# A change to a kernel

A Trainium2 kernel in raw Bass. Each change is traced through the code before it is run; then its result is given, and at the end why.

## The inputs

From the reference program:

~~~python
D_MODEL = 1024
BATCH = 1
SEQ = 512
DEPTH = 2
N_MIXERS = 2
EPS = 1e-6
LRU_WIDTH = 1280
LRU_BLOCKS = 10
LRU_BLOCK_W = LRU_WIDTH // LRU_BLOCKS
LRU_CONV = 4
LRU_C = 8.0
N_HEADS = 16
HEAD_DIM = 64
N_KV = 4
GROUP = N_HEADS // N_KV
N_BRANCH = 3
CMP_BLOCK = 32
CMP_STRIDE = 16
CMP_HIDDEN = 256
SEL_BLOCK = 64
N_SELECT = 8
WINDOW = 512
Q_BLOCK = 64
FORCED_BONUS = 1e4
NEG = -1e30
Q_COLS = N_HEADS * HEAD_DIM
KV_COLS = 2 * N_KV * HEAD_DIM
NSA_IN = Q_COLS + N_BRANCH * KV_COLS + N_BRANCH * N_HEADS
D_FF = 3072
FFN_CONV = 3
GRID_W = 64
Q_BLOCK_2 = 128
N_BRANCHES = 4
BRANCH_WIDTH = 256
A_Q_HEADS = 4
A_KV_HEADS = 2
A_HEAD_DIM = 64
ROPE_THETA = 10000.0
SSM_HEADS = 4
SSM_HEAD_DIM = 64
SSM_GROUPS = 2
SSM_STATE = 128
SSM_CONV = 5
SSM_CHUNK = 128
DIFF_HEADS = 4
DIFF_QK_DIM = 32
DIFF_V_DIM = 64
REL_BUCKETS = 32
REL_MAX_DIST = 128
SGU_GROUPS = 4
SGU_GROUP_DIM = 64
SGU_CHUNK = 128
N_EXPERTS = 16
EC_CAPACITY = 2
D_FF_EXPERT = 1024
PLE_DIM = 256
IN_WIDTH = sum(IN_SIZES)
def setup_inputs(seed=0):
    out = dict(first_inputs(seed))
    for name, value in second_inputs(seed + 1).items():
        if name != "x":
            out[name + "_2"] = value
    return out
def setup_inputs(seed=0):
    import zlib
    import numpy as np
    out = dict(_drawn_inputs(seed))
    spreads = {}
    factors = {'nsa_cmp_b1': 4.101,
     'g_qnorm_2': 8.0,
     'g_knorm_2': 8.0,
     'conv_b_2': 2.722,
     'd_skip_2': 4.017,
     'lambda_q2_2': 3.868,
     'lambda_k2_2': 5.006,
     'g_sgu_2': 2.762,
     'b_spatial_2': 2.82,
     'g_ple_2': 4.461}
    for name, (base, spread) in spreads.items():
        noise = np.random.default_rng([zlib.crc32(name.encode()), seed]).standard_normal(out[name].shape)
        drawn = base * np.exp(spread * noise) if base else spread * noise
        out[name] = __import__('jax').numpy.asarray(drawn.astype(out[name].dtype))
    for name, factor in factors.items():
        out[name] = (out[name] * factor).astype(out[name].dtype)
    return out
~~~

## The kernel

This version passes the check below. Parts that the changes do not touch are left out, as marked.

~~~python
from contextlib import ExitStack, contextmanager
import numpy as np
import concourse.bass as bass
from concourse import mybir
F32 = mybir.dt.float32
U32 = mybir.dt.uint32
F32R = mybir.dt.float32r
ALU = mybir.AluOpType
ACT = mybir.ActivationFunctionType
X = mybir.AxisListType.X
P = 128
TOK = 512
TT = TOK // P
# ... lines 14 to 22 left out
FF_N = FF // P
# ... lines 24 to 61 left out
def const_tables():
    p = np.arange(P)[:, None]
    eye = np.eye(P)
    tables = {
        "ident": eye,
# ... lines 67 to 100 left out
    for name, a in tables.items():
# ... lines 102 to 121 left out
        self.before = []
class Steps:
# ... lines 124 to 128 left out
    def wait(self):
        self.eng.wait_ge(self.sem, self.n if self.trip is None else self.trip + self.n)
# ... lines 131 to 142 left out
def build(nc, io):
# ... lines 144 to 167 left out
    PS = whole.enter_context(nc.psum_tensor("PS", [P, 8, TOK], F32))
    def par(name, i=0, n=1):
        at, _ = pcol[name]
        return PAR[:, bass.ds(at + i, n)]
    def cst(name, a=0, n=None):
        at, w = ccol[name]
        n = w - a if n is None else n
        return CST[:, at + a:at + a + n]
# ... lines 176 to 183 left out
    def bank(b, a=0, n=TOK):
        return PS[:, b, a:a + n]
# ... lines 186 to 211 left out
        last.update(block=None, sems=sems, stack=stack)
# ... lines 213 to 248 left out
    def prefetch(sp, w, upto=None):
        for j in range(len(w.before), w.slots if upto is None else upto):
# ... lines 251 to 287 left out
    def spread_tokens(pe, s, b):
        pe.wait_ge(s["inverse"], 1)
        for t in range(TT):
            mm = nc.tensor.matmul(bank(b, t * P, P), R4[:, t:t + 1].to_broadcast([P, P]), cst("ident"), start=True, stop=True)
# ... lines 292 to 310 left out
        add = lambda a, b: nc.vector.tensor_tensor(squares[a], squares[a], squares[b], ALU.add).then_inc(s[paired], 1)
# ... lines 312 to 321 left out
    def defer_inverse(dve, s, before, between, mean=None):
# ... lines 323 to 342 left out
    def split_weights(pool, s, w, high, used, width=None):
        width = w.width if width is None else width
# ... lines 345 to 359 left out
    def weight_high(act, s, w, u, j, trip, high, used, width=None):
        width = w.width if width is None else width
# ... lines 362 to 365 left out
    def weight_low(dve, s, w, u, j, high, width=None):
        width = w.width if width is None else width
# ... lines 368 to 377 left out
    def keep_busy(b, n):
        for _ in range(n):
            nc.tensor.matmul(bank(b, 0, P), cst("ident"), cst("ident"), start=True, stop=True)
# ... lines 381 to 399 left out
    class Output:
        def __init__(self, s, w, src, src_ready, high, x_high):
            self.s, self.w, self.src, self.src_ready, self.high, self.x_high = s, w, src, src_ready, high, x_high
        def act(self, u, i=None, j=None):
            s, w = self.s, self.w
            i, j = (u // w.slots, u % w.slots) if i is None else (i, j)
# ... lines 406 to 425 left out
        def dve(self, u, i=None, j=None):
            s, w = self.s, self.w
            i, j = (u // w.slots, u % w.slots) if i is None else (i, j)
# ... lines 429 to 433 left out
        def pe(self, u, i=None, j=None, banks=range(KD), bank_free=None):
            s, w = self.s, self.w
            i, j = (u // w.slots, u % w.slots) if i is None else (i, j)
# ... lines 437 to 508 left out
    def recurrent():
        with stage("x0 x1 x2 x3 par1 par2 const1 const2 multiplied gates x_copied conv root2 gated dve_step" + NORM
# ... lines 511 to 619 left out
            def _(act):
# ... lines 621 to 645 left out
                def sigmoids(n):
# ... lines 647 to 650 left out
                    nc.scalar.activation(RG[j], bank(4 + j), ACT.Sigmoid, bias=par("gb0", n)).then_inc(s["r_i"], 1)
                    nc.scalar.activation(IG[j], bank(6 + j), ACT.Sigmoid, bias=par("gb1", n)).then_inc(s["r_i"], 1)
# ... lines 653 to 811 left out
    def ffn(l, following, prev):
# ... lines 813 to 818 left out
        with stage("used a_scaled conv gelu gated dve_step padded" + DEFER + OUT) as (block, s):
# ... lines 820 to 858 left out
            def _(act):
# ... lines 860 to 869 left out
                def unit(i, j, ahead=2):
# ... lines 871 to 876 left out
                    nc.scalar.activation(CV[j], CV[j], ACT.Gelu_apprx_tanh,
                                         bias=par("ffn_cb", l * FF_N + n)).then_inc(s["gelu"], 1)
# ... lines 879 to 893 left out
                for m in range(KD):
                    prev.add(m)
                defer_dve(dve, s, column("ffn_g", l * KD), XH, XL)
                for j in range(2):
                    v.memset(AB[j][:, 0:FF_K - 1], 0.0).then_inc(s["padded"], 1)
                defer_sums(dve, s, SQ)
                defer_inverse(dve, s, lambda: low(2, 2), lambda: low(3, 3))
                dve.wait_ge(s["padded"], 2)
                def unit(i, j, ahead=True):
                    n = i * 2 + j
                    cw = lambda k: par("ffn_cw", (l * FF_N + n) * FF_K + k)
                    dve.wait_ge(s["used"], 2 * n + 1)
                    v.tensor_tensor(AB[j][:, FF_K - 1:], bank(j), R, ALU.mult).then_inc(s["a_scaled"], 1)
                    dve.wait_ge(s["a_scaled"], n + 1)
                    step(v.tensor_scalar(CV[j], AB[j][:, 0:TOK], cw(0), None, ALU.mult))
                    step(v.scalar_tensor_tensor(out=CV[j], in0=AB[j][:, 1:1 + TOK], scalar=cw(1), in1=CV[j],
                                                op0=ALU.mult, op1=ALU.add))
                    v.scalar_tensor_tensor(out=CV[j], in0=AB[j][:, 2:2 + TOK], scalar=cw(2), in1=CV[j],
                                           op0=ALU.mult, op1=ALU.add).then_inc(s["conv"], 1)
                    if ahead:
                        low(2 * n + 4, 2 * j)
                    else:
                        out.dve(j)
                    dve.wait_ge(s["gelu"], n + 1)
                    step(v.tensor_tensor(CV[j], CV[j], R, ALU.mult))
                    dve.wait_ge(s["used"], 2 * n + 2)
                    v.tensor_tensor(arc(n), CV[j], bank(2 + j), ALU.mult).then_inc(s["gated"], 1)
                    if ahead:
                        low(2 * n + 5, 2 * j + 1)
                with step.loop(0, FF_N // 2 - 1, 2 * 3) as i:
                    for j in range(2):
                        unit(i, j)
                for j in range(2):
                    unit(FF_N // 2 - 1, j, False)
                out.rest(dve, out.dve, 2)
        return out
    nsa_in = Weights(io["nsa_in"], 0, 4, D)
    ATT = " scored maxed exped weighed turned copied summed_v"
    SB = [wk(2 * b, 2).rearrange("p (m n) -> p m n", m=2) for b in range(3)]
    PT = [wk(6 + 2 * b, 2).rearrange("p (m n) -> p m n", m=2) for b in range(2)]
    NM, RS, RC, CO = ([SM[:, at + 2 * b:at + 2 * b + 2] for b in range(3)]
                      for at in (480, 488, 496, 504))
    class Item:
        def __init__(self, scores, bias, weigh, values, outs, scale=None):
            self.scores, self.bias, self.weigh, self.values, self.outs = scores, bias, weigh, values, outs
            self.scale = scale
    def shifted(items, n):
        return sum(1 if x.bias is None else 2 for x in items[0:n + 1])
    def att_pe(pe, s, items, then, before, lead):
        def score(n):
            if n >= 2:
                if items[n - 2].bias is None:
                    pe.wait_ge(s["exped"], 2 * (n - 1))
                else:
                    pe.wait_ge(s["maxed"], shifted(items, n - 2))
            for m, (q, k) in enumerate(items[n].scores):
                mm = nc.tensor.matmul(bank(2 * (n % 2) + m), q, k, start=True, stop=True)
            mm.then_inc(s["scored"], 1)
        def turn(n):
            pe.wait_ge(s["weighed"], sum(len(x.values) for x in items[0:n + 1]))
            if n:
                pe.wait_ge(s["copied"], n)
            for m in range(len(items[n].values)):
                for kb in range(TT):
                    mm = nc.tensor.transpose(bank(6 + m, kb * P, P), SB[n % 3][:, m, kb * P:(kb + 1) * P], cst("ident"))
            mm.then_inc(s["turned"], 1)
        def values(n):
            x = items[n]
            pe.wait_ge(s["copied"], n + 1)
            before(n)
            for kb in range(TT):
                for m, out in enumerate(x.outs):
                    mm = nc.tensor.matmul(out, x.values[m][kb], PT[n % 2][:, m, kb * P:kb * P + P],
                                          start=(kb == 0), stop=(kb == TT - 1))
            mm.then_inc(s["summed_v"], 1)
        lead(score)
        for n in range(len(items)):
            if n + 2 < len(items):
                score(n + 2)
            turn(n)
# ... lines 974 to 979 stand in the diff
            act.wait_ge(s["maxed"], shifted(items, n))
            if items[n].bias is None and n >= 3:
                act.wait_ge(s["turned"], n - 2)
            for m in range(2):
                buf = SB[n % 3][:, m]
                if items[n].bias is None:
                    ins = nc.scalar.activation(buf, bank(2 * (n % 2) + m), ACT.Exp, bias=NM[n % 3][:, m:m + 1],
                                               scale=items[n].scale[:, m:m + 1], accum_out=RS[n % 3][:, m:m + 1])
                else:
                    ins = nc.scalar.activation(buf, buf, ACT.Exp, bias=NM[n % 3][:, m:m + 1], scale=-1.0,
                                               accum_out=RS[n % 3][:, m:m + 1])
                ins.then_inc(s["exped"], 1)
        def copy(n):
            act.wait_ge(s["turned"], n + 1)
            if n >= 2:
                act.wait_ge(s["summed_v"], n - 1)
            maps = len(items[n].values)
            nc.scalar.activation(PT[n % 2][:, 0:maps], PS[:, 6:6 + maps], ACT.Copy).then_inc(s["copied"], 1)
        exps(0)
        for n in range(len(items)):
            if n + 1 < len(items):
                exps(n + 1)
            copy(n)
            then(n)
    def att_dve(dve, s, step, items, then, lead):
        def shift(n):
            dve.wait_ge(s["scored"], n + 1)
            if items[n].bias is None:
                step(nc.vector.tensor_reduce(NM[n % 3], PS[:, 2 * (n % 2):2 * (n % 2) + 2], X, ALU.max, negate=True))
                nc.vector.tensor_tensor(NM[n % 3], NM[n % 3], items[n].scale, ALU.mult).then_inc(s["maxed"], 1)
                return
            if n >= 3:
                dve.wait_ge(s["turned"], n - 2)
            for m in range(2):
                nc.vector.tensor_tensor_reduce(SB[n % 3][:, m], bank(2 * (n % 2) + m), items[n].bias, 1.0, 3e38,
                                               ALU.add, ALU.min, NM[n % 3][:, m:m + 1]).then_inc(s["maxed"], 1)
        lead(shift)
        for n in range(len(items)):
            if n and n + 1 < len(items):
                shift(n + 1)
            dve.wait_ge(s["exped"], 2 * (n + 1))
            step(nc.vector.reciprocal(RC[n % 3], RS[n % 3]))
            for ins in items[n].weigh(step, SB[n % 3], RC[n % 3], CO[n % 3]):
                ins.then_inc(s["weighed"], 1)
            then(n)
    nsa_v = Weights(io["nsa_v"], 4, 4, D)
    nsa_w1 = Weights(io["nsa_w1"], 0, 4, D)
    nsa_out = Weights(io["nsa_out"], 4, 4, D)
    ROWS = KV * N_CMP
    BLK = [x[:, 0:CMP // 2 * ROWS].rearrange("p (l q h c) -> p l q h c", l=CMP // 2, q=2, h=2) for x in (wk(16, 4), wk(0, 4))]
    def block_part(v, n):
        h, q, a, odd = n // 8, n // 4 % 2, n // 2 % 2, n % 2
        rows = slice(64 * q, 64 * q + 64)
        src = ar(8 + 2 * v + h)[rows].rearrange("p (c l o) -> p o l c", l=STRIDE // 2, o=2)
        at, _ = pcol["cmp_pos"]
        first = at + v * CMP + a * STRIDE
        pos = PAR[rows, first + odd:first + STRIDE:2].unsqueeze(2).to_broadcast([64, STRIDE // 2, N_CMP])
        return nc.vector.tensor_tensor(BLK[v][64 * odd:64 * odd + 64, a * 8:a * 8 + 8, q, h, :],
                                       src[:, odd, :, a:a + N_CMP], pos, ALU.add)
    VT = ar(16, 4).rearrange("p (t c) -> p t c", t=TT)
    GT = SM[:, 0:TT * 48].rearrange("p (t c) -> p t c", t=TT)
    WG = wk(10)[:, 0:KD * 48]
    W2 = wk(11)
    WH = [extra(6, 2), extra(8, 2)]
    XH, XL = [wk(k) for k in range(KD)], [HT[:, k] for k in range(KD)]
    SQ, R = [ar(8 + k) for k in range(KD)], wk(9)
    FEAT = [wk(12 + b) for b in range(2)]
    GATES = wk(14)[0:48]
    WGH = wk(15)[:, 0:KD * 48]
    def sparse_project(prev):
        with stage("in_proj free v_feat v_turned g_w g_high g_low g_in g_feat g_turned w2 v_out gates gates_seen k_blocks" + DEFER) as (block, s):
            def at(u):
                return (nsa_in, u % 4, u // 4) if u < 16 else (nsa_v, u - 16, 0)
            @block.sync
            def _(sp):
                for j in range(4):
                    prev.slot_free(sp, 4 + j)
                    prefetch(sp, nsa_v, j + 1)
                sp.dma_start(WG, io["nsa_gate"]).then_inc(s["g_w"], 16)
                sp.dma_start(W2, io["nsa_w2"]).then_inc(s["w2"], 16)
# ... lines 1060 to 1065 left out
            def _(pe):
                def turn_values(u):
# ... lines 1068 to 1070 left out
                    for t in range(TT):
                        mm = nc.tensor.transpose(bank(4 + u % 2, t * P, P), FEAT[u % 2][:, t * P:(t + 1) * P], cst("ident"))
# ... lines 1073 to 1092 left out
                for t in range(TT):
                    mm = nc.tensor.transpose(bank(7, t * 48, 48), GATES[:, t * P:(t + 1) * P], cst("ident")[0:48, 0:48])
# ... lines 1095 to 1166 left out
    with stage("used blocks hidden turned act_in padded k_in v_in k_out v_out hot rows rows_out rows_stored gain") as (block, s):
# ... lines 1168 to 1195 left out
        def _(pe):
# ... lines 1197 to 1208 left out
            for v in range(2):
                pe.wait_ge(s["hidden"], v + 1)
                for h in range(2):
                    mm = nc.tensor.transpose(bank(4 + 2 * v + h, 0, ROWS), HBLK[v][:, h * P:(h + 1) * P],
                                             cst("ident")[0:ROWS, 0:ROWS])
# ... lines 1214 to 1232 left out
        def _(act):
# ... lines 1234 to 1237 left out
            for v in range(2):
                act.wait_ge(s["turned"], v + 1)
                for h in range(2):
                    nc.scalar.activation(HID[:, v, h].rearrange("p q g c -> p (q g) c")[:, :, 0:N_CMP],
                                         bank(4 + 2 * v + h, 0, ROWS).rearrange("p (g c) -> p g c", g=KV),
                                         ACT.Gelu_apprx_tanh, bias=par("cmp_b1", 2 * v + h)).then_inc(s["act_in"], 1)
# ... lines 1244 to 1251 left out
    def sparse_attention():
        with stage("scored maxed exped weighed turned copied summed_v o_copied dve_step spread" + OUT) as (block, s):
# ... lines 1254 to 1269 left out
            def _(pe):
# ... lines 1271 to 1286 left out
                def turn(n):
# ... lines 1288 to 1291 left out
                    for m in range(2):
                        if compressed:
                            mm = nc.tensor.transpose(bank(6, m * P, P), SB[n % 3][:, m, 0:P], cst("ident"))
                        else:
                            for kb in range(t + 1):
                                mm = nc.tensor.transpose(bank(6 + m, kb * P, P), SB[n % 3][:, m, kb * P:(kb + 1) * P], cst("ident"))
# ... lines 1298 to 1336 left out
            def _(act):
                def exps(n):
# ... lines 1339 to 1346 left out
                    for m in range(2):
                        buf = SB[n % 3][:, m, 0:P * (t + 1)]
                        nc.scalar.activation(buf, buf, ACT.Exp, bias=NM[n % 3][:, m:m + 1], scale=-1.0,
# ... lines 1350 to 1444 left out
    def mix_project(l, prev):
# ... lines 1446 to 1469 left out
        with stage(sems + DEFER) as (block, s):
# ... lines 1471 to 1495 left out
            def _(pe):
# ... lines 1497 to 1508 left out
                def turn_values(v, at):
                    pe.wait_ge(s["free"], freed(unit[("v3", "v4", "v0", "v1", "v2")[v]]))
                    for t in range(TT):
                        mm = nc.tensor.transpose(bank(at, t * P, P), FEAT[v % 2][:, t * P:(t + 1) * P], cst("ident"))
# ... lines 1513 to 1516 left out
                def turn_x(c):
                    pe.wait_ge(s["silu"], c + 1)
                    for t in range(TT):
                        mm = nc.tensor.transpose(bank(6 + c, t * P, P), ar(SX + c)[:, t * P:(t + 1) * P], cst("ident"))
# ... lines 1521 to 1538 left out
                for t in range(TT):
                    mm = nc.tensor.transpose(bank(5, t * 8, 8), DTR[:, t * P:(t + 1) * P], cst("ident")[0:8, 0:8])
# ... lines 1541 to 1549 left out
                for t in range(TT):
                    mm = nc.tensor.transpose(bank(6, t * P, P)[0:8], DA[:, t * 8:(t + 1) * 8], cst("ident"))
# ... lines 1552 to 1554 left out
                for d, rows in enumerate((FS, BS)):
                    for t in range(TT):
                        mm = nc.tensor.transpose(bank(7, (d * TT + t) * 8, 8), rows[:, t * P:(t + 1) * P], cst("ident")[0:8, 0:8])
# ... lines 1558 to 1614 left out
            def _(act):
# ... lines 1616 to 1620 left out
                def silu(i):
                    act.wait_ge(s["conv"], i + 1)
                    nc.scalar.activation(ar(SX + i), ar(SX + i), ACT.Silu, bias=par("ssm_cb", l * 6 + i)).then_inc(s["silu"], 1)
# ... lines 1624 to 1713 left out
            def _(dve):
# ... lines 1715 to 1719 left out
                def evict(name, out, scale=None):
                    n = unit[name]
                    dve.wait_ge(s["in_proj"], n + 1)
                    if scale is None:
# ... lines 1724 to 1799 left out
                bias = par("dt_bt", 8 * l, 8).unsqueeze(1).to_broadcast([P, TT, 8])
                step(v.tensor_tensor(by_head(DL), by_head(bank(5, 0, 32)), bias, ALU.add))
# ... lines 1802 to 1902 left out
    BIAS = extra(0, 7).rearrange("p (h m) -> p h m", h=4)
    def difference_items():
# ... lines 1905 to 1909 left out
        items = []
        for c in range(2):
            for hh in range(2):
                h = 2 * c + hh
                for t in range(TT):
                    bias = BIAS[:, h, 3 * P - P * t:3 * P - P * t + TOK]
                    at = lambda m: slice(64 * hh + 32 * m, 64 * hh + 32 * m + 32)
                    items.append(Item([(ar(CQ + c)[at(m), t * P:(t + 1) * P], ar(CK + c)[at(m)]) for m in range(2)],
                                      bias, weigh,
                                      [[VM[:, kb, CV_ + h * 64:CV_ + h * 64 + 64] for kb in range(TT)]],
                                      [bank(4 + c, t * P, P)[64 * hh:64 * hh + 64]]))
        return items
    def mixers(l):
# ... lines 1923 to 1943 left out
        def scan_act(act, s, n):
# ... lines 1945 to 1951 left out
            if sb:
                nc.scalar.activation(out[:, 0:sb * P], of[:, 0:sb * P], ACT.Exp, bias=bwd).then_inc(s["scan_exped"], 1)
            nc.scalar.activation(out[:, sb * P:(sb + 1) * P], MR[h][1][:, sb * P:(sb + 1) * P],
                                 ACT.Exp, bias=bwd).then_inc(s["scan_exped"], 1)
            nc.scalar.activation(out[:, (sb + 1) * P:(sb + 2) * P], MR[h][0][:, sb * P:(sb + 1) * P],
                                 ACT.Exp, bias=fwd).then_inc(s["scan_exped"], 1)
            if sb < TT - 1:
                nc.scalar.activation(out[:, (sb + 2) * P:], to[:, (sb + 1) * P:],
                                     ACT.Exp, bias=fwd).then_inc(s["scan_exped"], 1)
# ... lines 1961 to 1967 left out
        with stage("rows2 rows3 bias masked g_in scan_exped weighted y_in x_normed") as (block, s):
            @block.sync
            def _(sp):
                for h in (2, 3):
                    load_sums(sp, h).then_inc(s[f"rows{h}"], 16)
                sp.dma_start(BIAS, skewed).then_inc(s["bias"], 16)
                prefetch(sp, branch[l])
                for h in (2, 3):
                    sp.wait_ge(s[f"rows{h}"], 16)
                sp.wait_ge(s["bias"], 16)
            @block.tensor
            def _(pe):
                products(s, 0)
                products(s, 1)
                for n in range(CUT):
                    scan_pe(pe, s, n)
            @block.scalar
            def _(act):
                for n in range(CUT):
                    scan_act(act, s, n)
            @block.vector
            def _(dve):
                v = nc.vector
                def mask(h):
                    if h >= 2:
                        dve.wait_ge(s[f"rows{h}"], 16)
                    for d, name in enumerate(("after", "before")):
                        by_tile = lambda x: x.rearrange("p (t c) -> p t c", t=TT)
                        v.tensor_tensor(by_tile(MR[h][d]), by_tile(SUM_ROWS[h][:, d]),
                                        cst(name).unsqueeze(1).to_broadcast([P, TT, P]), ALU.add).then_inc(s["masked"], 1)
                def x_normed(k):
                    gain = par("mix_g", l * KD + k) if l else G12[:, k:k + 1]
                    v.scalar_tensor_tensor(out=HT[:, k], in0=XT[:, k], scalar=gain, in1=wk(9),
                                           op0=ALU.mult, op1=ALU.mult).then_inc(s["x_normed"], 1)
                mask(0)
                mask(1)
                for n in range(CUT):
                    scan_dve(dve, s, n)
                    if n in (3, 5):
                        mask(2 + n // 4)
                    else:
                        x_normed(n if n < 3 else n - 1 if n < 5 else n - 2)
        scanned = s
        ROOTS, RH = SM[:, 308:312 + 4 * TT], SM[:, 312:312 + 4 * TT].rearrange("p (t c h) -> p t c h", t=TT, c=2)
        lam_init = 0.8 - 0.6 * float(np.exp(-0.3 * l))
        items = difference_items() + grouped_items()
        GROUPED = 4 * TT
        w = branch[l]
        SG, PR = [wk(j) for j in range(4)], [wk(4 + j) for j in range(4)]
        WH = [RING[:, 6], RING[:, 7]]
        XS = [HT[:, k] for k in range(KD)] + [wk(BR + k) for k in range(2 * NB)]
        XH = [ar(8 + k) for k in range(KD + 2 * NB)]
        X_ORDER = [0, 1, 2, 3, 4, 5, 6, 7, 14, 15, 8, 9, 10, 11, 12, 13]
        with stage("gated squared summed mean spread inverse root normed o_out dve_step merge_step gates_in gates free o_scaled"
                   + ATT + HEAD_NORM + SPLIT + OUT) as (block, s):
            s = {**scanned, **s}
            out = Output(s, mix_out[l], arc, lambda eng, u: eng.wait_ge(s["merge_step"], 3 * u + 3),
                         [wk(8 + 2 * b, 2) for b in range(2)], [ar(16 + b) for b in range(2)])
            @block.sync
            def _(sp):
                sp.wait_ge(s["masked"], 8)
                sp.wait_ge(s["scan_exped"], exps(len(SCAN) - 1))
                prefetch(sp, mix_out[l], 2)
                stream(sp, w, s["gates_in"])
                for j in range(4):
                    sp.wait_ge(s["gates_in"], KD * NB - 3 + j)
                    prefetch(sp, mix_out[l], 3 + j)
                prefetch(sp, mix_out[l])
                load_router(l)(sp)
            @block.tensor
            def _(pe):
                def lead(score):
                    for n in range(CUT, len(SCAN)):
                        scan_pe(pe, s, n)
                        if n in (12, 13):
                            score(n - 12)
                    pe.wait_ge(s["gated"], 1)
                def head_sums(c):
                    pe.wait_ge(s["hn_squared"], c + 1)
                    for t in range(TT):
                        mm = nc.tensor.matmul(bank(5, t * 4 + 2 * c, 2), wk(10 + c)[:, t * P:(t + 1) * P], cst("half"),
                                              start=True, stop=True)
                    mm.then_inc(s["hn_summed"], 1)
                def then(n):
                    if n == 3:
                        token_sums(pe, s, "squared", 2, [wk(10), wk(11)], 7)
                    if n == GROUPED - 2:
                        pe.wait_ge(s["mean"], 1)
                    if n == GROUPED + 2:
                        pe.wait_ge(s["hn_copied"], 2)
                        head_sums(0)
                        head_sums(1)
                def before(n):
                    if n == GROUPED:
                        pe.wait_ge(s["hn_copied"], 1)
                    if n == GROUPED + TT:
                        pe.wait_ge(s["hn_mean"], 1)
                att_pe(pe, s, items, then, before, lead)
                tile = lambda k: slice(k * P, (k + 1) * P)
                pe.wait_ge(s["exped"], 2 * len(items) - 2)
                pe.wait_ge(s["w_high"], 1)
                for k in range(KD):
                    pe.wait_ge(s["x_high"], k + 1)
                    nc.tensor.matmul(bank(0), r(WH[0][:, tile(k)]), r(XH[k]), start=(k == 0), stop=False)
                pe.wait_ge(s["w_split"], 1)
                for k in range(KD):
                    nc.tensor.matmul(bank(0), r(slot(w, 0)[:, tile(k)]), r(XH[k]), start=False, stop=False)
                pe.wait_ge(s["exped"], 2 * len(items))
                pe.wait_ge(s["inverse"], 1)
                for t in range(TT):
                    mm = nc.tensor.matmul(bank(2, t * P, P), R4[:, t:t + 1].to_broadcast([P, P]), cst("ident"), start=True, stop=True)
                mm.then_inc(s["spread"], 1)
                for c, b in ((0, 3), (1, 7)):
                    for t in range(TT):
                        for h in range(2):
                            mm = nc.tensor.matmul(bank(b, t * P, P)[64 * h:64 * h + 64], RH[:, t, c, h:h + 1].to_broadcast([P, 64]),
                                                  cst("ident"), start=True, stop=True)
                    mm.then_inc(s["spread"], 1)
                for k in range(KD):
                    pe.wait_ge(s["x_low"], k + 1)
                    nc.tensor.matmul(bank(0), r(WH[0][:, tile(k)]), r(XS[k]), start=False, stop=(k == KD - 1))
                def branch_part(j):
                    in_unit(w, j, 4 + j, WH, list(zip(XH, XS))[KD + 2 * j:KD + 2 * j + 2], KD).then_inc(s["gates_in"], 1)
                for j in range(NB):
                    if j:
                        pe.wait_ge(s["w_split"], j + 1)
                        if j >= 2:
                            pe.wait_ge(s["normed"], j)
                        in_unit(w, j, j, WH, list(zip(XH, XS))[0:KD])
                    pe.wait_ge(s["x_low"], min(KD + 2 * j + 4, 2 * KD))
                    if j < 2:
                        pe.wait_ge(s["o_out"], j + 1)
                    if j == 3:
                        pe.wait_ge(s["normed"], 4)
                    branch_part(j)
                with pe.Fori(1, KD) as i:
                    for j in range(NB):
                        n = i * NB + j
                        pe.wait_ge(s["w_split"], n + 1)
                        pe.wait_ge(s["free"], n + 1)
                        in_unit(w, j, j, WH, list(zip(XH, XS))[0:KD])
                        branch_part(j)
                out.pe(0, banks=(0, 4, 1, 5, 2, 6, 3, 7), bank_free=lambda m: pe.wait_ge(s["free"], KD * NB + 1 + m % 4))
                out.rest(pe, out.pe, 1)
            @block.scalar
            def _(act):
                def x_high(k):
                    high_part(XH[k], XS[k]).then_inc(s["x_high"], 1)
                def square(c):
                    act.wait_ge(s["summed_v"], 8 * (c + 1))
                    act.wait_ge(s["summed"], 1)
                    nc.scalar.activation(wk(10 + c), bank(4 + c), ACT.Square).then_inc(s["hn_squared"], 1)
                    nc.scalar.activation(wk(BR + 4 + c), bank(4 + c), ACT.Copy, scale=par("diff_g", l)).then_inc(s["hn_copied"], 1)
                def output(c):
                    act.wait_ge(s["summed_v"], GROUPED + TT * (c + 1))
                    nc.scalar.activation(wk(BR + c), bank(4 + c), ACT.Copy).then_inc(s["o_out"], 1)
                def then(n):
                    if n == 1:
                        for c in range(2):
                            act.wait_ge(s["gated"], c + 1)
                            nc.scalar.activation(wk(10 + c), wk(BR + 2 + c), ACT.Square).then_inc(s["squared"], 1)
                        act.wait_ge(s["x_normed"], KD)
                    if n in (9, 17):
                        square(n // 8 - 1)
                    elif 2 <= n < 11:
                        x_high(n - 2 if n < 9 else n - 3)
                    if n in (11, 12):
                        weight_high(act, s, w, n - 11, n - 11, 0, WH, s["gates_in"])
                    if n in (13, 14):
                        x_high(n + 1)
                    if n == GROUPED + TT + 1:
                        output(0)
                    if n == GROUPED + TT + 2:
# ... lines 2141 to 2147 left out
                att_act(act, s, items, then)
# ... lines 2149 to 2170 left out
            def _(dve):
# ... lines 2172 to 2182 left out
                def lead(shift):
                    dve.wait_ge(s["bias"], 16)
# ... lines 2185 to 2190 left out
                def then(n):
# ... lines 2192 to 2196 left out
                    if GROUPED + 1 <= n <= GROUPED + 4:
                        x_low(2 * (n - GROUPED) - 2)
                        x_low(2 * (n - GROUPED) - 1)
                    if n == GROUPED + TT:
# ... lines 2201 to 2203 left out
                    if n == GROUPED + TT + 1:
                        weight_low(dve, s, w, 0, 0, WH)
                    if n == GROUPED + TT + 2:
# ... lines 2207 to 2209 left out
                att_dve(dve, s, step, items, then, lead)
# ... lines 2211 to 2300 left out
    def route(l, prev):
# ... lines 2302 to 2309 left out
        with stage("scaled squared logits_in logits_out logits_t sums_in sums_out summed mean root act_exp aff_ready aff_t tok_t tok_out "
# ... lines 2311 to 2324 left out
            def _(pe):
# ... lines 2326 to 2346 left out
                for t in range(TT):
                    mm = nc.tensor.transpose(bank(0, t * P, P)[0:EXPERTS], AF[:, t], cst("ident"))
                mm.then_inc(s["aff_t"], 1)
                for t in range(TT):
                    for half in range(2):
# ... lines 2352 to 2354 left out
                        for k in range(4):
                            mm = nc.tensor.transpose(bank(2 + n % 4, k * P, P), HT[:, 4 * half + k, t * P:(t + 1) * P], cst("ident"))
# ... lines 2357 to 2360 left out
                for t in range(TT):
                    mm = nc.tensor.transpose(bank(6, t * EXPERTS, EXPERTS), PL[:, t * P:(t + 1) * P],
                                             cst("ident")[0:EXPERTS, 0:EXPERTS])
                mm.then_inc(s["places_t"], 1)
            @block.scalar
            def _(act):
# ... lines 2367 to 2376 left out
                for t in range(TT):
                    nc.scalar.activation(AF[:, t], bank(1, t * EXPERTS, EXPERTS), ACT.Exp, bias=MXR[:, t:t + 1],
# ... lines 2379 to 2416 left out
    def experts(l):
# ... lines 2418 to 2436 left out
        with stage("used first_in first_out x_in x_out silu hidden turned h_out y_high y_low combs back added hots sel_in sel_out n_high n_low") as (block, s):
# ... lines 2438 to 2445 left out
            def _(pe):
# ... lines 2447 to 2497 left out
                def pair(i, parity, first=False, final=False):
# ... lines 2499 to 2525 left out
                    for k in range(KD):
                        pe.wait_ge(s["hidden"], i * 2 + k // 4 + 1)
                        mm = nc.tensor.transpose(bank(6 + k // 4, (k % 4) * P, P), HID[:, k // 4, (k % 4) * P:(k % 4 + 1) * P],
                                                 cst("ident"))
# ... lines 2530 to 2794 left out
def lay_out(a):
# ... lines 2796 to 2893 left out
    return {k: np.ascontiguousarray(v) for k, v in out.items()}
# ... lines 2895 to 2901 left out
def kernel(**inputs):
# ... lines 2903 to 2906 left out
    io = {name: nc.dram_tensor(name, a.shape, mybir.dt.from_np(a.dtype), kind="ExternalInput").ap()
          for name, a in arrays.items()}
# ... lines 2909 to 2912 left out
~~~

## The check

Each version is built for the chip and then run in the instruction-level simulator with its race detector on. The run must end, and the outputs must be finite and agree with the reference within bounds. A version can fail by a data race, a semaphore race, a deadlock, NaN or inf, wrong values, a read of memory that it has not written, or a refusal by the build. The simulator fills memory that was never written with NaN and refuses most reads of bytes that still belong to an earlier tile.

## Change 1, to the kernel above

~~~diff
--- before.py
+++ after.py
@@ -974,6 +974,9 @@
             if n:
                 values(n - 1)
                 then(n - 1)
+                if items[n].bias is not None:
+                    for _ in range(2):
+                        nc.tensor.matmul(bank(7, 3 * P, P), cst("ident"), cst("ident"), start=True, stop=True)
         values(len(items) - 1)
     def att_act(act, s, items, then):
         def exps(n):
~~~

### Trace

1. The one hunk, in `att_pe` after `values(n - 1)` and `then(n - 1)`: when `items[n].bias is not None`, two fp32 matmuls `ident` × `ident` write `bank(7, 3 * P, P)`, that is PSUM bank 7, columns 384:512, all 128 partitions, with `start=True, stop=True`. No semaphore is waited on or incremented.

2. Which trips run it. `items = difference_items() + grouped_items()` and `GROUPED = 4 * TT` = 16. `difference_items` makes 2·2·4 = 16 items, each with a `BIAS` slice, which agrees with 16. Under `if n:` the new matmuls run for n = 1..15. The body of `grouped_items` is left out; the `bias is None` path with `scale` suggests those items skip the block.

3. Legality. Output [128, 128] fp32 lies inside one bank. Both operands are `cst("ident")` in SBUF, which `turn(n)` on the same engine has already read. `keep_busy` has the same form. Nothing here for the build to refuse.

4. Does attention itself use bank 7 for n ≤ 15? A difference item has `values` of length 1, so `turn` runs `range(len(items[n].values))` = m 0 only and writes bank 6. `copy` has `maps` = 1 and reads `PS[:, 6:7]`. Scores use banks 0 to 3, outputs `bank(4 + c)`. Bank 7 is untouched by these. For n = 16, if it has two maps, `turn(16)` writes bank 7 after the last added pair at n = 15. The Trainium skill's page "TensorE: Matmul & The Clock Gate" states that matmuls start and end in program order, so those writes land after, and `copy(16)` waits `turned` ≥ 17. Closed.

5. Other users of bank 7 in this stage. The PE `then` holds `if n == 3: token_sums(pe, s, "squared", 2, [wk(10), wk(11)], 7)`. The last argument 7 is the bank: `head_sums` beside it uses bank 5, and a later line `if n == GROUPED - 2: pe.wait_ge(s["mean"], 1)` fits a guard for bank 7. That wait runs in trip n = 15, just before `turn(16)` reuses bank 7. So the passing code leaves bank 7 to the token sums and their reader from trip 4 until trip 15.

6. Trips by hand.
- n = 1, 2, 3: the added pair comes before `token_sums`. Earlier use of bank 7 by `scan_pe` is left out; `lead` ends with `pe.wait_ge(s["gated"], 1)`.
- n = 4: `score(6)`, `turn(4)`, `values(3)`, `then(3)` = `token_sums` into bank 7, whose last matmul presumably increments `summed` (ACT waits `s["summed"]` ≥ 1 in `square`). The very next PE instructions are the added pair into bank 7, with no wait between.
- n = 5..14: the pair repeats each trip. PE waits only on `exped`/`maxed`, `weighed`, `copied`.
- n = 15: `then(14)` waits `mean` ≥ 1, then the pair. This trip is ordered after the reader.

7. Is the reader of the sums ordered against trips 4..14? The reader is another engine, released by the completion of `token_sums` and signalling `mean`. The body of `token_sums` and the DVE lines 2192 to 2196 that increment `mean` are left out. From the printed lines: the pair at n = 4 follows the sums directly, and PE has seen nothing issued after the reader, since the reader cannot begin until the sums finish. If the reader runs in DVE `then(k)`, pairs before trip k+1 have no PE increment that DVE must see first in every case: DVE `shift(n + 1)` waits `scored` ≥ n+2, issued at trip n−1, and `exped` gives no later PE point. The pairs of trips k−1 and k come after `score(k+1)` and are not ordered before DVE `then(k)`; trip k needs only `weighed` for item k, which DVE increments before `then(k)`. So some added pair overlaps the read whatever k is.

8. Same bytes or only the same bank? By analogy with `spread_tokens` reading `R4[:, t:t + 1]` and with `head_sums`, the sums are likely a few low columns, so columns 384:512 may be disjoint and data survive; `start=True` clears bits, not data. The Trainium skill's page "PSUM — Partial Sum Buffer" states that a TensorE write and another engine's read in one bank and quadrant collide even at disjoint columns. The added output covers all four quadrants, so any partition the reader touches collides. If the sums span 512 columns, the bytes overlap as well.

9. Remaining places. No accumulation group is open in bank 7 across a pair, as `token_sums` completes inside `then(3)`. Semaphore counts are unchanged, so no deadlock or semaphore race arises.

10. Weighing. The first fault is the unordered PE write to bank 7 against the read of the token sums between trips 4 and 14, ahead of the `mean` guard at trip 15. It is missing ordering on every schedule. Wrong values would follow only on byte overlap and rank later. The version is forecast to fail by a PSUM bank conflict; a pass would need the detector to accept disjoint columns.

Verdict before the run: it fails with a data race (chance of passing: 22 in 100).

### Result

The version failed with a data race.

~~~text
PsumBankConflict: PSUM bank conflict (core 0): DVE READ(PS) and the earlier PE WRITE(PS) both use PSUM bank 7, partitions 0-31, and nothing orders them: the earlier instruction is PE instruction #6671 and engine DVE is only synchronized with PE instructions through #6669.
Prior Instruction I-9827 :  PE Matmult out=[dt.float32@PS_set+3968:[[4096, 128], [1, 128]]] in=[dt.float32@CST_set:[[3686, 128], [1, 128]], dt.float32@CST_set:[[3686, 128], [1, 128]]] start_tensor_calc=True stop_tensor_calc=True tile_size=(128, 128) tile_position=(0, 0) 
Current Instruction I-11170 : DVE TensorScalarPtr wait:S[st9_summed]>=1 out=[dt.float32@SM_set+308:[[512, 128], [1, 4]]] in=[dt.float32@PS_set+3584:[[4096, 128], [1, 4]], 0.00390625, 0.000001] op0=AluOpType.mult reverse0=False op1=AluOpType.add reverse1=False apply_transpose=False is_tensor_scalar_addr=False is_scalar_tensor_tensor=False is_tensor_tensor_scan=False negate_second_output=False  update:S[st9_mean]++1
~~~

## Trying a fix

Step 7 found this fault, and step 8 its disjoint-column form: DVE I-11170 reads four columns at 3584 after `summed`, while added PE I-9827 (#6671) writes 128 from 3968 in bank 7. DVE is synchronized only through #6669. Bank 6 just before the transposes needs no new wait.

~~~diff
--- before.py
+++ after.py
@@ -954,4 +954,7 @@
             if n:
                 pe.wait_ge(s["copied"], n)
+                if items[n].bias is not None:
+                    for _ in range(2):
+                        nc.tensor.matmul(bank(6, 3 * P, P), cst("ident"), cst("ident"), start=True, stop=True)
             for m in range(len(items[n].values)):
                 for kb in range(TT):
@@ -975,7 +978,4 @@
                 values(n - 1)
                 then(n - 1)
-                if items[n].bias is not None:
-                    for _ in range(2):
-                        nc.tensor.matmul(bank(7, 3 * P, P), cst("ident"), cst("ident"), start=True, stop=True)
         values(len(items) - 1)
     def att_act(act, s, items, then):
~~~

Both matmuls remain in trips 1 to 15 but now write bank 6 after `copied` reaches `n`, so `copy(n - 1)` has finished reading. The transpose for `kb` = 3 overwrites columns 384:512 before `turned` releases `copy(n)`. Bank 7 returns to its passing use, and no count changes. The remaining risk is a left-out reader of bank 6, but the existing transposes already write that bank under the same waits, so a pass is very likely. Chance of passing: 95 in 100.

The patched version passed the check.

The pass confirms that the conflict is gone with both matmuls kept in trips 1 to 15 (not run on a chip). The patch cures it and adds no wait: the pair sits under the waits of `turn(n)`, whose transposes overwrite its columns. What it gives up is the place after `values(n - 1)`: the pair now stands ahead of the transposes, whose `turned` releases `copy(n)`. The printed code shows no second place to mend.

## Why change 1 failed

The deciding rule, from the message and from the Trainium skill's page "PSUM — Partial Sum Buffer", is that two engines must be ordered by bank and quadrant, not by address. Before the change no printed PE line wrote bank 7 between the sums and `pe.wait_ge(s["mean"], 1)` at `n == GROUPED - 2`.

That page reports a collision error and wrong read data at disjoint columns, so a run on a chip could end with that error, and with wrong sums read, if the two overlap in time (not run).

The trace in hindsight. Steps 6 and 8 decided it, and both hold: the trip 4 pair follows the sums with no wait, and disjoint columns still collide. Step 6's "PE waits only on `exped`/`maxed`, `weighed`, `copied`" is loose: in trips 5 to 14 `score(n + 2)` tests `items[n]`, which has a bias, so these scores wait on `maxed` alone. Steps 5 to 8 rested on left-out lines: that 7 is the bank, that `token_sums` increments `summed`, that DVE reads and signals `mean`. The message shows the DVE read of bank 7, its wait on `summed` and its increment of `mean`, which bears these out. It also settles step 8's doubt: the sums read are four low columns, the bytes are disjoint, and the checker refuses that too. Step 10's "Wrong values would follow only on byte overlap" is false for a chip: the collision measurements named above include wrong reads without shared bytes.

To carry over. When an access is added to a seemingly free PSUM region, list every other engine's access to the same bank and quadrants over all trips that run it, and find the wait that orders each; unused columns are not free in a bank and quadrant that hold a pending result.
